# Adaptive-norm layer with S5 scan, retention, gated branches and squared-ReLU MLP

A Trainium2 kernel in Tile, and a series of changes to it. Each change is traced through the code, then its result is given.

The kernel runs one layer over four super-blocks of 512 prompt rows, with the sample rows carried through super-block 1. `fetch` streams weights by DMA into `wraw` tiles, and `refill` splits each into a float32r pair, `whi` on ScalarE and `wlo` on GpSimd, held in a ring of five. `block` multiplies these pairs with split activations into `pd` banks of PSUM and hands each finished bank to an `evac` function, while generators advanced by `tick` interleave the S5, normalisation and modulation work, using `pm` banks. `setup` computes the first modulation rows and half of the first normalisation, and block `u` calls `mid` between its second and third weight units for the other half. Tile places the semaphores and gives out the slots, in code order within each tag.

## The inputs

The reference program's inputs, by name, type and shape:

~~~text
x_prompt: float32 [1, 2048, 1024]
x_sample: float32 [8, 8, 1024]
c_prompt: float32 [1, 1024]
c_sample: float32 [8, 1024]
state_ret: float32 [1, 8, 4, 128, 128]
state_ssm_re: float32 [1, 8, 32, 64]
state_ssm_im: float32 [1, 8, 32, 64]
w_ada: float32 [1, 1024, 6144]
b_ada: float32 [1, 6144]
norm1_g: float32 [1, 1024]
norm2_g: float32 [1, 1024]
w_in: float32 [1, 1024, 4608]
ssm_lambda_re: float32 [1, 32, 64]
ssm_lambda_im: float32 [1, 32, 64]
ssm_log_dt: float32 [1, 32]
ssm_b_re: float32 [1, 32, 64, 16]
ssm_b_im: float32 [1, 32, 64, 16]
ssm_c_re: float32 [1, 32, 16, 64]
ssm_c_im: float32 [1, 32, 16, 64]
ssm_d: float32 [1, 32, 16]
w_glu: float32 [1, 512, 512]
w_br: float32 [1, 512, 1024]
w_bs: float32 [1, 512, 1024]
w_out: float32 [1, 1024, 1024]
w_up: float32 [1, 1024, 4096]
w_down: float32 [1, 4096, 1024]
norm_f_g: float32 [1024]
~~~

## The kernel

This version passes the check below. Parts that the changes do not touch are left out, as marked.

~~~python
import math
from contextlib import ExitStack
import numpy as np
import concourse.bass as bass
import concourse.tile as tile
from concourse import mybir
from concourse._compat import with_exitstack
F32 = mybir.dt.float32
F32R = mybir.dt.float32r
I32 = mybir.dt.int32
AF = mybir.ActivationFunctionType
ALU = mybir.AluOpType
AX = mybir.AxisListType
P = 128
D = 1024
SB = 512
NSB = 4
SS = 1
H = 4
G = 32
EPS = 1e-6
RING, RAW = 5, 2
ADA_W = 6 * D
SPLITS = dict(q=0, k=512, v=1024, g=1536, u=2048, gr0=2560, gr1=3072, gs0=3584, gs1=4096)
# ... lines 25 to 62 left out
def raw_ap(t, offset, ap):
    return bass.AP(tensor=t.tensor, offset=t.offset + offset, ap=ap)
class Layer:
    def __init__(self, tc, es, i, o):
        self.tc, self.nc, self.i, self.o = tc, tc.nc, i, o
        pool = lambda name, bufs, **k: es.enter_context(tc.tile_pool(name=name, bufs=bufs, **k))
# ... lines 69 to 79 left out
    def unit(self, name, dt=F32, shape=(P, 4, 512)):
        return self.up.tile(list(shape), dt, tag="u", name=name)
    def work(self, name, shape, dt=F32):
        n = int(np.prod(shape[1:]))
        assert n <= 1024
        if n <= 512:
            return self.w2.tile(list(shape), dt, tag="w2", name=name)
        return self.w4.tile(list(shape), dt, tag="w4", name=name)
    def small(self, name, n, p=P):
        return self.sm.tile([p, n], F32, tag="s", name=name)
    def bank(self, name, shape):
        return self.pm.tile(list(shape), F32, tag="pm", name=name)
    def spawn(self, gen, wait=0):
        f = [gen, wait]
        self.fillers.append(f)
        if not wait:
            self.step(f)
        return f
    def step(self, f):
        try:
            f[1] = next(f[0]) or 1
        except StopIteration:
            self.fillers.remove(f)
    def tick(self):
        for f in list(self.fillers):
            f[1] -= 1
            if f[1] <= 0:
                self.step(f)
    def finish(self, *fs):
        while any(f in self.fillers for f in fs):
            self.tick()
    def views(self, name):
# ... lines 112 to 122 left out
        elif name[:2] == "up":
            w, c0, nk = i["w_up"], 512 * int(name[2]), 8
        else:
            g, h = int(name[2]), "ab".index(name[3])
            w, c0, nk = i["w_down"][:, 512 * g:512 * g + 512, :], 512 * h, 4
        w = w[0].rearrange("(k p) n -> p k n", p=P)
        return [w[:, 2 * u:2 * u + 2, c0:c0 + 512] for u in range(nk // 2)]
    def plan(self, names):
        self.names = list(names)
        self.stream = [(n, v) for n in names for v in self.views(n)]
        self.fetched, self.split, self.used = 0, 0, 0
        self.rawq, self.wq = {}, {}
        self.at = 0
    def fetch(self):
        if self.fetched < len(self.stream):
            t = self.raw.tile([P, 2, 512], F32, name="wraw")
            self.nc.sync.dma_start(t, self.stream[self.fetched][1])
            self.rawq[self.fetched] = t
            self.fetched += 1
    def refill(self):
        nc = self.nc
        if self.split < len(self.stream):
            raw = self.rawq.pop(self.split)
            hi = self.ring.tile([P, 2, 512], F32R, name="whi")
            lo = self.ring.tile([P, 2, 512], F32R, name="wlo")
            nc.scalar.activation(hi, raw, AF.Copy)
            nc.gpsimd.tensor_sub(lo, raw, hi)
            self.wq[self.split] = (hi, lo)
            self.split += 1
        self.fetch()
    def weight(self, name):
        assert self.stream[self.used][0] == name, (self.stream[self.used][0], name)
        self.used += 1
        return self.wq.pop(self.used - 1)
    def block(self, name, kind, src, evac=None, sample=None, order="k", mid=None):
        nc = self.nc
        assert self.names[self.at] == name, (self.names[self.at], name)
        self.at += 1
        nu = sum(1 for n, _ in self.stream[self.used:self.used + 4] if n == name)
        nk = 2 * nu
        if order != "jd":
            banks = [self.pd.tile([P, 512], F32, tag="pd", name=f"pd_{name}") for _ in range(4)] if kind else []
            sb = self.bank(f"ps_{name}", [P, 512]) if sample else None
        def products(k, j, w, kk, cols):
            hi, lo = w
            if kind == "T":
                a = slice(j * P, j * P + P)
                xh, xl = src(k, j)
                xh, xl = xh[:, cols], xl[:, cols]
                mm = [(hi[:, kk, a], xh), (hi[:, kk, a], xl), (lo[:, kk, a], xh)]
            else:
                xh, xl = src(k, j)
                mm = [(xh, hi[:, kk]), (xh, lo[:, kk]), (xl, hi[:, kk])]
            for z, (a, b) in enumerate(mm):
                nc.tensor.matmul(banks[j][:, cols], a, b, start=(k == 0 and z == 0),
                                 stop=(k == nk - 1 and z == 2))
        def sample_products(k, w, kk):
            st = sample[0](k)
            m = st.shape[-1]
            for z in range(2):
                nc.tensor.matmul(sb[:m], st, w[z][:, kk], start=(k == 0 and z == 0),
                                 stop=(k == nk - 1 and z == 1))
        full = slice(0, 512)
        due = getattr(self, "due", False)
        if order == "k":
            for u in range(nu):
                w = self.weight(name)
                for j in range(4 if kind else 0):
                    for kk in range(2):
                        products(2 * u + kk, j, w, kk, full)
                    if u == nu - 1:
                        evac(j, banks[j])
                    if due and j == 0:
                        self.refill()
                        due = False
                    self.tick()
                if sample:
                    for kk in range(2):
                        sample_products(2 * u + kk, w, kk)
                    if u == nu - 1:
                        self.spawn(sample[1](sb))
                    if kind is None:
                        if due:
                            self.refill()
                        self.tick()
                due = True
                if mid and u == nu // 2 - 1:
                    mid()
            self.due = due
            return
        ws = [self.weight(name) for u in range(nu)]
        if due:
            self.refill()
        self.due = False
        if order == "jd":
            ws += [self.weight(name[:3] + "b") for _ in range(2)]
            self.at += 1
            for j in range(4):
                for d in range(2):
                    bk = self.pd.tile([P, 512], F32, tag="pd", name=f"pd_{name}")
                    for u in range(nu):
                        for kk in range(2):
                            xh, xl = src(2 * u + kk, j)
                            hi, lo = ws[2 * d + u]
                            for z, (a, w) in enumerate(((xh, hi[:, kk]), (xh, lo[:, kk]), (xl, hi[:, kk]))):
                                nc.tensor.matmul(bk, a, w, start=(u + kk + z == 0), stop=(2 * u + kk + z == 5))
                        if u == nu - 1:
                            evac(j, bk, d)
                        self.tick()
                        if j == 3 and not sample:
                            self.refill()
            if sample:
                for d in range(2):
                    sb = self.bank(f"ps_{name}", [P, 512])
                    for u in range(nu):
                        for kk in range(2):
                            for z in range(2):
                                nc.tensor.matmul(sb, sample[0](2 * u + kk), ws[2 * d + u][z][:, kk],
                                                 start=(u + kk + z == 0), stop=(u + kk + z == 3))
                        self.tick()
                        self.refill()
                    self.spawn(sample[1](sb, d))
            return
        if order == "j":
            for j in range(4):
                for u in range(nu):
                    for kk in range(2):
                        products(2 * u + kk, j, ws[u], kk, full)
                    if u == nu - 1:
                        evac(j, banks[j])
                    self.tick()
                    if j == 3 and not sample:
                        self.refill()
        else:
            for h in range(2):
                for u in range(nu):
# ... lines 259 to 274 left out
    def rsqrt(self, v, n, p=P):
        nc = self.nc
        y = self.small("y", n, p)
        t = self.small("t", n, p)
        nc.vector.tensor_scalar(y.bitcast(I32), v.bitcast(I32), -0.5, 1597463007.0, op0=ALU.mult, op1=ALU.add)
        for _ in range(3):
            nc.vector.tensor_mul(t, v, y)
            nc.vector.tensor_mul(t, t, y)
            nc.vector.tensor_scalar(t, t, -0.5, 1.5, op0=ALU.mult, op1=ALU.add)
            nc.vector.tensor_mul(y, y, t)
        return y
    def row_rstd(self, x, p=P):
        nc = self.nc
        ss = self.small("ss", 2, p)
        for h in range(2):
            junk = self.work("junk", [p, 512])
            nc.scalar.activation(junk, x[:, 512 * h:512 * h + 512], AF.Square, accum_out=ss[:, h:h + 1])
        yield 1
        v = self.small("v", 1, p)
        nc.vector.tensor_scalar(v, ss[:, 0:1], ss[:, 1:2], 1.0 / D, op0=ALU.add, op1=ALU.mult)
        nc.vector.tensor_scalar(v, v, EPS, None, op0=ALU.add)
        return self.rsqrt(v, 1, p)
    def now(self, gen):
        while True:
            try:
                next(gen)
            except StopIteration as e:
                return e.value
    def norm_t(self, x, s, b, hh, hl, j, xn=None):
        nc = self.nc
        r = yield from self.row_rstd(x)
# ... lines 306 to 317 left out
        for q in range(2):
            self.norm_out(pts[q], q, s, b, hh, hl, j)
            yield 1
    def norm_out(self, pt, q, s, b, hh, hl, j):
        nc = self.nc
        m = self.work("m", [P, 4, P])
        for a in range(4):
            k = 4 * q + a
            nc.vector.tensor_scalar(m[:, a], pt[:, a], s[:, k:k + 1], b[:, k:k + 1], op0=ALU.mult, op1=ALU.add)
        c = slice(j * P, j * P + P)
        nc.scalar.activation(hh[q][:, :, c], m, AF.Copy)
        nc.gpsimd.tensor_sub(hl[q][:, :, c], m, hh[q][:, :, c])
# ... lines 330 to 343 left out
    def split_sample(self, st, m):
        nc = self.nc
        nc.scalar.activation(st[:, :, 0:64], m, AF.Copy)
        nc.vector.tensor_sub(st[:, :, 64:P], m, st[:, :, 0:64])
    def sample_t(self, x, n, name):
        pt = self.bank(name, [P, n, 64])
        for k in range(n):
            self.nc.tensor.transpose(pt[:, k], x[:, k * P:k * P + P], self.ident[:64, :64])
        return pt
    def sample_sum(self, sb):
        t = self.work("st", [64, 512])
        self.nc.scalar.activation(t, sb[64:P], AF.Copy)
        self.nc.vector.tensor_add(t, t, sb[0:64])
        return t
    def setup(self):
        nc, i = self.nc, self.i
        cst = self.const
        V = nc.vector
        dma = nc.sync.dma_start
        self.c = c = cst.tile([P, C_N], F32, name="cpk")
# ... lines 364 to 366 left out
        dma(c, i["cpk"])
        self.ident = c[:, C_ID:C_ID + P]
        self.mask = c[:, C_MASK:C_MASK + P]
        self.modd = self.dram.tile([9, ADA_W], F32, name="modd")
        self.usc = self.dram.tile([512, 512], F32, name="usc")
        self.usc2 = self.dram.tile([512, 64], F32, name="usc2")
        self.ysc = self.dram.tile([512, 512], F32, name="ysc")
        self.ysc2 = self.dram.tile([512, 64], F32, name="ysc2")
        self.s5c = self.dram.tile([8, P, 2048], F32, name="s5c")
        self.modT = cst.tile([P, 48, 9], F32, name="modT")
        self.s1 = cst.tile([P, 8, 9], F32, name="s1")
        self.s2 = cst.tile([P, 8, 9], F32, name="s2")
        self.gT = cst.tile([P, 2, 8], F32, name="gT")
        self.R = cst.tile([P, H, P], F32, name="R")
        self.cT = cst.tile([P, 8, 41], F32R, name="cT")
# ... lines 382 to 386 left out
        def load(n):
            for a in range(2):
                dma(wa[2 * n + a], wv[:, 4 * a:4 * a + 4, 512 * n:512 * n + 512])
        xu = [self.unit("x0", shape=(P, 2, D)) for _ in range(2)]
        ba = self.unit("ba", shape=(9, 2048))
        load(0)
        self.x_rows(xu[0][:, 0], 0, 0)
        dma(ba, raw_ap(i["b_ada"], 0, [[0, 9], [1, 2048]]))
        self.x_rows(xu[0][:, 1], 0, 1)
        load(2)
        for j in range(2, 4):
            self.x_rows(xu[1][:, j - 2], 0, j)
        self.fetch()
        load(1)
        self.fetch()
        load(3)
        th = self.work("th", [9, D])
        nc.scalar.activation(th, cc, AF.Tanh, scale=0.5)
        V.scalar_tensor_tensor(th, th, 1.0, cc, op0=ALU.add, op1=ALU.mult)
        V.tensor_scalar(th, th, 0.5, None, op0=ALU.mult)
        pt = self.bank("pt", [P, 8, 9])
        for k in range(8):
            nc.tensor.transpose(pt[:, k], th[:, k * P:k * P + P], self.ident[:9, :9])
        pg = self.bank("pg", [P, 16])
        nc.tensor.transpose(pg, gn, self.ident[:16, :16])
        z = self.unit("z", shape=(P, 8, 41))
        V.memset(z, 0.0)
        V.tensor_copy(self.cT, z)
        V.tensor_copy(z[:, :, 0:9], pt)
        nc.scalar.activation(self.cT[:, :, 0:9], z[:, :, 0:9], AF.Copy)
        V.tensor_sub(self.cT[:, :, 32:41], z[:, :, 0:9], self.cT[:, :, 0:9])
        V.tensor_copy(self.gT.rearrange("p a k -> p (a k)"), pg)
        V.memset(self.R, 0.0)
        self.hh = [self.unit("hh", F32R) for _ in range(2)]
        self.hl = [self.unit("hl", F32R) for _ in range(2)]
        x = [xu[j // 2][:, j % 2] for j in range(4)]
        def ada(n):
            pa = self.bank(f"ps_ada{n}", [P, 512])
            for k in range(8):
                nc.tensor.matmul(pa[:9], z[:, k, 0:9], wa[2 * n + k // 4][:, k % 4], start=(k == 0), stop=(k == 7))
            self.mod_out(n, pa[0:9], ba[:, 512 * n:512 * n + 512])
        def turn(q, j):
            pt = self.bank("pt", [P, 4, P])
            for a in range(4):
                k = 4 * q + a
                nc.tensor.transpose(pt[:, a], x[j][:, k * P:k * P + P], self.ident)
            return pt
        def half(q):
            ada(q)
            if q == 0:
                for j in range(2):
                    r = self.now(self.row_rstd(x[j]))
                    V.tensor_scalar(x[j], x[j], r, None, op0=ALU.mult)
            pts = [turn(q, j) for j in range(2)]
            ada(2 + q)
            self.scales(2 + q)
            for j in range(4):
                if q == 0 and j > 1:
                    r = self.now(self.row_rstd(x[j]))
                    V.tensor_scalar(x[j], x[j], r, None, op0=ALU.mult)
                if j > 1:
                    pts.append(turn(q, j))
                self.norm_out(pts[j], q, self.s1[:, :, 0], self.modT[:, 0:8, 0], self.hh, self.hl, j)
        half(0)
        self.late_setup = self.s5_setup()
        next(self.late_setup)
        for _ in range(RING):
            self.refill()
        return lambda: half(1)
    def mod_out(self, n, p, bias):
        nc = self.nc
        t = self.work("mt", [9, 512])
        nc.vector.tensor_add(t, p, bias)
        if n in (4, 5, 10, 11):
            nc.sync.dma_start(self.modd[:, 512 * n:512 * n + 512], t)
        pt = self.bank("ptm", [P, 4, 9])
        for a in range(4):
            nc.tensor.transpose(pt[:, a], t[:, a * P:a * P + P], self.ident[:9, :9])
        nc.vector.tensor_copy(self.modT[:, 4 * n:4 * n + 4], pt)
    def scales(self, n):
        V = self.nc.vector
        s, g = (self.s1, 0) if n < 4 else (self.s2, 1)
        k = slice(4 * (n % 2), 4 * (n % 2) + 4)
        V.tensor_scalar(s[:, k], self.modT[:, 4 * n:4 * n + 4], 1.0, None, op0=ALU.add)
        V.tensor_mul(s[:, k], s[:, k], self.gT[:, g, k, None].to_broadcast([P, 4, 9]))
    def ada(self, n):
        nc, i = self.nc, self.i
        def evac(sb):
            t = self.work("mt", [9, 512])
            bi = self.work("bi", [9, 512])
            nc.sync.dma_start(bi, raw_ap(i["b_ada"], 512 * n, [[0, 9], [1, 512]]))
            nc.scalar.activation(t, sb[32:41], AF.Copy)
            yield 2
            nc.vector.tensor_add(t, t, bi)
            nc.vector.tensor_add(t, t, sb[0:9])
            if n in (4, 5, 10, 11):
                nc.sync.dma_start(self.modd[:, 512 * n:512 * n + 512], t)
            yield 1
            pt = self.bank("pt", [P, 4, 9])
            for a in range(4):
                nc.tensor.transpose(pt[:, a], t[:, a * P:a * P + P], self.ident[:9, :9])
            yield 1
            nc.vector.tensor_copy(self.modT[:, 4 * n:4 * n + 4], pt)
            if n in (8, 9):
                self.scales(n)
        self.block(f"ada{n}", None, None, sample=(lambda k: self.cT[:, k], evac))
    def mod_row(self, t, n, p=P):
        if p == P:
            src = raw_ap(self.modd, n * D, [[0, P], [1, D]])
        else:
            src = raw_ap(self.modd, ADA_W + n * D, [[0, 8], [ADA_W, 8], [1, D]])
        self.nc.sync.dma_start(t, src)
    def s5_setup(self):
        nc, i = self.nc, self.i
        cst = self.const
        V = nc.vector
        self.cs5 = cs5 = cst.tile([P, 5, G], F32, name="cs5")
        self.carry = cst.tile([P, G], F32, name="carry")
        self.g0 = cst.tile([P, G], F32, name="g0")
        W = self.unit("s5w", shape=(P, 32, 64))
        cnt = [0]
        def new():
            cnt[0] += 1
            return W[:, cnt[0] - 1]
# ... lines 511 to 516 left out
        bc = self.unit("s5bc", shape=(P, 4, G, 16))
        Bb, Bs, Cn, Cs = (bc[:, a] for a in range(4))
        for a, (x0, x1) in ((0, ("ssm_b_re", "ssm_b_im")), (1, ("ssm_b_im", "ssm_b_re"))):
            nc.sync.dma_start(bc[0:64, a], i[x0][0].rearrange("g p m -> p g m"))
# ... lines 521 to 525 left out
        dcol = cst.tile([P, G], F32, name="dcol")
        V.memset(dcol, 0.0)
        nc.sync.dma_start(dcol[112:P], i["ssm_d"][0].rearrange("g m -> m g"))
        yield
        V.memset(self.carry, 0.0)
        V.memset(self.g0, 0.0)
        pl = self.bank("pl", [P, 2, G])
        for a in range(2):
            nc.tensor.transpose(pl[:, a], lam[:, 2 * a:2 * a + 2].rearrange("g a p -> g (a p)"), self.ident[:G, :G])
        l2 = new()
        V.tensor_copy(l2, pl.rearrange("p a g -> p (a g)"))
# ... lines 537 to 640 left out
        yield
        pr, pi, vr, vs = (pw[:, 256 * a:256 * a + 256].rearrange("p (g d) -> p g d", d=8) for a in range(4))
        V.tensor_copy(pr[:, :, 0], br[:, lo])
        V.tensor_copy(pi[:, :, 0], bi[:, lo])
        for n in (1, 2, 4):
            sh = [P, G, n]
            ar, ai = pr[:, :, 0:n], pi[:, :, 0:n]
            er = pr[:, :, n - 1:n].to_broadcast(sh)
            ei = pi[:, :, n - 1:n].to_broadcast(sh)
            q1, q2 = t1[:, :, 0:n], t2[:, :, 0:n]
            V.tensor_mul(q1, ar, er)
# ... lines 652 to 654 left out
            V.tensor_mul(q2, ai, er)
            V.tensor_add(pi[:, :, n:2 * n], q1, q2)
        V.memset(vr[:, :, 7], 1.0)
        V.memset(vs[:, :, 7], 0.0)
        for e in range(7):
            V.tensor_copy(vr[:, :, e], pr[:, :, 6 - e])
            V.tensor_copy(vs[:, :, e], pi[:, :, 6 - e])
        V.tensor_scalar(vs[0:64], vs[0:64], -1.0, None, op0=ALU.mult)
        yield
        Ca = self.unit("s5ca", shape=(P, G, 64))
        Sa = self.unit("s5sa", shape=(P, G, 64))
        tm = [self.unit("s5tm", shape=(P, 2, G, 32)) for _ in range(2)]
        V.memset(Ca[:, :, 0], 1.0)
        V.memset(Sa[:, :, 0], 0.0)
        V.tensor_copy(Ca[:, :, 1], co[:, G:])
        V.tensor_copy(Sa[:, :, 1], s[:, G:])
        er, ei = r, z
        for n in (2, 4, 8, 16, 32):
            e1r, e1i = Ca[:, :, n // 2], Sa[:, :, n // 2]
            q1, q2 = t1[:, :, 0], t2[:, :, 0]
            V.tensor_mul(q1, e1r, e1r)
            V.tensor_mul(q2, e1i, e1i)
            V.tensor_sub(er[:, 0:G], q1, q2)
            V.scalar_tensor_tensor(ei[:, 0:G], e1r, 2.0, e1i, op0=ALU.mult, op1=ALU.mult)
            sh = [P, G, n]
            b0, b1 = er[:, 0:G, None].to_broadcast(sh), ei[:, 0:G, None].to_broadcast(sh)
            for eng, m, x0, x1, op, dst in ((V, tm[0], b0, b1, ALU.subtract, Ca), (nc.gpsimd, tm[1], b1, b0, ALU.add, Sa)):
                q1, q2 = m[:, 0, :, 0:n], m[:, 1, :, 0:n]
                eng.tensor_tensor(q1, Ca[:, :, 0:n], x0, op=ALU.mult)
                eng.tensor_tensor(q2, Sa[:, :, 0:n], x1, op=ALU.mult)
                eng.tensor_tensor(dst[:, :, n:2 * n], q1, q2, op=op)
        V.tensor_scalar(Sa[0:64], Sa[0:64], -1.0, None, op0=ALU.mult)
        yield
        for a, t in ((1536, Ca), (1792, Sa)):
            nc.sync.dma_start(self.s5c.rearrange("s p n -> p s n")[:, :, a:a + 256],
                              t.rearrange("p (s g) c -> p s (g c)", s=8))
        k0 = pw[:, 1536:2048].rearrange("p (g m) -> p g m", m=16)
        V.tensor_mul(k0, self.c[:, None, C_L0:C_L0 + 16].to_broadcast(bsh), dcol[:, :, None].to_broadcast(bsh))
        yield 2
        sh = [P, 4, 8, 16]
        for st in range(8):
            g4 = slice(4 * st, 4 * st + 4)
            if st % 2 == 0:
                pk = self.unit("s5pk", shape=(P, 2, 2, 4, P))
            bx = self.unit("s5bx", shape=(P, 4, 512))
            bv, bt, bu, bw = (bx[:, a].rearrange("p (g e m) -> p g e m", g=4, m=16) for a in range(4))
            w1 = pk[:, st % 2, 0]
            m1 = pk[:, st % 2, 1].rearrange("p g (t m) -> p g t m", m=16)
            V.tensor_mul(bv, Bb[:, g4, None, :].to_broadcast(sh), vr[:, g4, :, None].to_broadcast(sh))
            nc.gpsimd.tensor_mul(bt, Bs[:, g4, None, :].to_broadcast(sh), vs[:, g4, :, None].to_broadcast(sh))
            nc.gpsimd.tensor_mul(m1, Cn[:, g4, None, :].to_broadcast(sh), pr[:, g4, :, None].to_broadcast(sh))
            V.tensor_mul(bu, Cs[:, g4, None, :].to_broadcast(sh), pi[:, g4, :, None].to_broadcast(sh))
            yield 1
            V.tensor_add(bv, bv, bt)
            nc.gpsimd.tensor_sub(m1, m1, bu)
            yield 2
            pw1 = self.bank("pw1", [P, 4, P])
            pk0 = self.bank("pk0", [P, 4, 16])
            for g in range(4):
                b1 = bx[:, 0, g * P:g * P + P]
                nc.tensor.transpose(pw1[:, g], b1, self.ident)
                nc.tensor.matmul(pk0[:, g], b1, Cn[:, 4 * st + g], start=True, stop=True)
            yield 1
            nc.scalar.activation(w1, pw1, AF.Copy)
            V.tensor_add(k0[:, g4], k0[:, g4], pk0)
            if st % 2:
                nc.sync.dma_start(self.s5c[st - 1:st + 1, :, 0:1024].rearrange("s p n -> p s n"),
                                  pk.rearrange("p s a g q -> p s (a g q)"))
            yield 1
            if st % 4 == 3:
                h = st // 4
                kk = self.unit("s5kk", shape=(P, 4, 4, 8, 16))
                for t in range(8):
                    pt = self.bank("pk1", [P, 256])
                    nc.tensor.matmul(pt, self.c[:, C_ID + 16 * (7 - t):C_ID + 16 * (7 - t) + P],
                                     k0[:, 16 * h:16 * h + 16].rearrange("p g m -> p (g m)"), start=True, stop=True)
                    nc.scalar.activation(kk.rearrange("p s g t m -> p (s g) t m")[:, :, t],
                                         pt.rearrange("p (g m) -> p g m", m=16), AF.Copy)
                    yield 1
                nc.sync.dma_start(self.s5c[4 * h:4 * h + 4, :, 1024:1536].rearrange("s p n -> p s n"),
                                  kk.rearrange("p s g t m -> p s (g t m)"))
    def s5(self, b, pace=6):
        nc = self.nc
        V = nc.vector
        smp = b == SS
        W = 72 if smp else 64
        cs5 = self.cs5
        usrc = self.usc.rearrange("(g m) (s c) -> s m g c", m=16, s=8)
        ydst = self.ysc.rearrange("(g m) (s c) -> s m g c", m=16, s=8)
        if smp:
# ... lines 745 to 748 left out
            XS = hs[:, 256:512].rearrange("p (g b) -> p g b", b=8)
# ... lines 750 to 755 left out
            for a in range(2):
                nc.tensor.transpose(ph[:, a], sv[:, a].rearrange("q h p -> q (h p)"), self.ident)
            yield 1
            V.tensor_copy(hs[:, 0:256], ph.rearrange("p a q -> p (a q)"))
        def step(st, UT):
            st4 = st % 4
            g0 = 4 * st
            g4 = slice(g0, g0 + 4)
            pk = self.unit("s5p", shape=(P, 2048))
            nc.sync.dma_start(pk, self.s5c[st])
            w1, m1, kk = (pk[:, 512 * a:512 * a + 512].rearrange("p (g q) -> p g q", g=4) for a in range(3))
            C, S = (pk[:, 1536 + 256 * a:1792 + 256 * a].rearrange("p (g c) -> p g c", g=4) for a in range(2))
            yield 4
            px = self.bank("px", [P, 4, W])
            for g in range(4):
                nc.tensor.matmul(px[:, g], w1[:, g], UT[:, 4 * st4 + g], start=True, stop=True)
            yield 1
            tp = self.unit("s5t", shape=(P, 2048))
            t1, t2, Gt = (tp[:, 256 * a:256 * a + 256].rearrange("p (g c) -> p g c", g=4) for a in range(3))
            Hp, q = (tp[:, 768 + 288 * a:768 + 288 * a + 4 * W].rearrange("p (g c) -> p g c", g=4) for a in range(2))
            Y = UT[:, 4 * st4:4 * st4 + 4]
            X = px[:, :, 0:64]
# ... lines 778 to 807 left out
        UT = []
# ... lines 809 to 862 left out
    def retention(self, b, q, k, v, g, rh, rl):
        nc = self.nc
        V = nc.vector
        c = self.c
        sp = lambda t, n: t[:, n * P:n * P + P]
        def chunk(n):
            R = self.R
# ... lines 870 to 916 left out
    def head_rstd(self, sq, od, od2, p):
        V = self.nc.vector
        ms = self.small("ms", H, p)
        V.tensor_reduce(ms, sq[:p], axis=AX.X, op=ALU.add)
        V.tensor_mul(ms, ms, od2)
        V.tensor_scalar(ms, ms, EPS, None, op0=ALU.add)
        f = self.rsqrt(ms, H, p)
        V.tensor_mul(f, f, od)
        return f
    def retention_sample(self, z, st):
        nc = self.nc
        V = nc.vector
# ... lines 929 to 960 left out
        def load(b):
            rts[b] = self.work("rt", [P, 2, H, P])
            nc.sync.dma_start(rts[b][:, 0], self.i["state_ret"][0, b].rearrange("h d e -> d h e"))
# ... lines 964 to 988 left out
        f = self.head_rstd(t, c[:, C_SOD:C_SOD + H], c[:, C_SOD2:C_SOD2 + H], 64)
        V.tensor_mul(o, po, f[:, :, None].to_broadcast([64, H, P]))
        V.tensor_mul(o, o, gn)
        yield 3
# ... lines 993 to 995 left out
    def x_rows(self, t, b, j):
        src = raw_ap(self.i["x_prompt"], (b * SB + P * j) * D, [[D, 8], [8 * D, 16], [1, D]])
        return self.nc.sync.dma_start(t, src)
    def xs_rows(self, t):
        self.nc.sync.dma_start(t, raw_ap(self.i["x_sample"], 0, [[D, 8], [8 * D, 8], [1, D]]))
    def ln1(self, b):
        self.hh = [self.unit("hh", F32R) for _ in range(2)]
        self.hl = [self.unit("hl", F32R) for _ in range(2)]
        xu = [self.unit("xu", shape=(P, 2, D)) for _ in range(2)]
        for j in range(4):
            self.x_rows(xu[j // 2][:, j % 2], b, j)
        if b == SS:
            self.hS = self.unit("hS", F32R, shape=(P, 8, P))
            xs = self.unit("xs", shape=(64, D))
            self.xs_rows(xs)
        yield 4
        fs = []
        for j in range(4):
            fs.append(self.spawn(self.norm_t(xu[j // 2][:, j % 2], self.s1[:, :, 0], self.modT[:, 0:8, 0],
                                             self.hh, self.hl, j, xu[j // 2][:, j % 2])))
            yield 6
        if b == SS:
            fs.append(self.spawn(self.norm_sample(xs, self.s1, self.modT[:, 0:8], self.hS)))
        while any(f in self.fillers for f in fs):
            yield 1
    def run(self):
        names = []
        late = iter(range(4, 12))
        for b in range(NSB):
            for n in ("u", "q", "k", "v", "g", "gr0", "gs0", "gr1", "gs1"):
                names.append(n)
                if b == 0 and n != "gs1":
                    names.append(f"ada{next(late)}")
            names += ["glu", "br0", "br1", "bs0", "bs1", "wo0", "wo1"]
            for g in range(9):
                if g < 8:
                    names.append(f"up{g}")
                if g > 0:
                    names += [f"dn{g - 1}a", f"dn{g - 1}b"]
        self.plan(names)
        self.mid = self.setup()
        late = iter(range(4, 12))
        for b in range(NSB):
            self.super_block(b, late)
        self.finish(*self.fillers)
    def super_block(self, b, late):
        nc = self.nc
        V = nc.vector
        c = self.c
        smp = b == SS
        hh, hl = self.hh, self.hl
        srcT = lambda h, l: (lambda k, j: (h[k // 4][:, k % 4], l[k // 4][:, k % 4]))
        srcN = lambda h, l: (lambda k, j: (h[k // 4][:, k % 4, j * P:j * P + P], l[k // 4][:, k % 4, j * P:j * P + P]))
        def more_ada():
            if b == 0:
                n = next(late, None)
                if n is not None:
                    self.ada(n)
        S = lambda st, ev: (lambda k: st[:, k], ev) if smp else None
        hS = zS = None
        if smp:
            hS = self.hS
            zS = self.unit("zS", shape=(64, 4, 512))
            gaS = self.dram.tile([64, 4, 512], F32, name="gaS")
        def ev_u(j, p):
            t = self.work("ue", [P, 512])
            nc.scalar.activation(t.rearrange("p (s n c) -> p n s c", s=8, n=4),
                                 p.rearrange("p (n s c) -> p n s c", s=8, n=4), AF.Copy)
            nc.sync.dma_start(self.usc[j * P:j * P + P], t)
        def ev_us(sb):
            t = self.sample_sum(sb)
            yield 2
            pt = self.sample_t(t, 4, "pus")
            yield 1
            t2 = self.work("ust", [P, 4, 64])
            V.tensor_copy(t2, pt)
            nc.sync.dma_start(self.usc2.rearrange("(f p) n -> p f n", p=P), t2)
        rot = self.unit("rot", shape=(P, 2, 512))
        nc.sync.dma_start(rot, self.i["rot"][b])
        if b == 0:
            s5 = self.spawn(self.late_setup, 2)
        self.block("u", "T", srcT(hh, hl), ev_u, S(hS, ev_us), mid=None if b else self.mid)
        if b:
            s5 = self.spawn(self.s5(b), 8)
        more_ada()
        qU, kU = self.unit("qU"), self.unit("kU")
        def ev_rot(dst):
            def f(j, p):
                t = self.work("rt2", [P, 512])
                V.tensor_mul(dst[:, j], p, rot[:, 0])
                V.tensor_mul(t[0:64], p[64:P], rot[64:P, 1])
                V.tensor_mul(t[64:P], p[0:64], rot[0:64, 1])
                nc.gpsimd.tensor_add(dst[:, j], dst[:, j], t)
            return f
        def ev_z(a):
            def f(sb):
                t = self.sample_sum(sb)
                if a < 3:
                    V.tensor_copy(zS[:, a], t)
                else:
                    nc.scalar.activation(zS[:, a], t, AF.Tanh, scale=0.5)
                    V.scalar_tensor_tensor(zS[:, a], zS[:, a], 1.0, t, op0=ALU.add, op1=ALU.mult)
                return
                yield
            return f
        self.block("q", "T", srcT(hh, hl), ev_rot(qU), S(hS, ev_z(0)))
        more_ada()
        self.block("k", "T", srcT(hh, hl), ev_rot(kU), S(hS, ev_z(1)))
        more_ada()
        if b == 0:
# ... lines 1106 to 1108 left out
        def ev_v(j, p):
            V.tensor_mul(vU[:, j].rearrange("p (h e) -> p h e", h=H), p.rearrange("p (h e) -> p h e", h=H),
                         c[:, C_VD:C_VD + H, None].to_broadcast([P, H, P]))
        def ev_g(j, p):
            nc.scalar.activation(gU[:, j], p, AF.Tanh, scale=0.5)
            V.scalar_tensor_tensor(gU[:, j], gU[:, j], 1.0, p, op0=ALU.add, op1=ALU.mult)
        self.block("v", "N", srcN(hh, hl), ev_v, S(hS, ev_z(2)))
        more_ada()
        self.block("g", "N", srcN(hh, hl), ev_g, S(hS, ev_z(3)))
        more_ada()
        self.finish(s5)
# ... lines 1120 to 1127 left out
        def ev_gate(n):
            def f(j, p):
                nc.scalar.activation(gate[n][:, j], p, AF.Tanh, scale=0.5)
            return f
        def ev_gS(a):
            def f(sb):
                t = self.sample_sum(sb)
                nc.scalar.activation(t, t, AF.Tanh, scale=0.5)
                nc.sync.dma_start(gaS[:, a], t)
                return
                yield
            return f
# ... lines 1140 to 1161 left out
        def ev_glu(j, p):
            t = self.work("tg", [P, 512])
            nc.scalar.activation(t, p, AF.Tanh, scale=0.25)
            V.scalar_tensor_tensor(t, t, 1.0, gw[:, j], op0=ALU.add, op1=ALU.mult)
            nc.scalar.activation(sh[:, j], t, AF.Copy)
            nc.gpsimd.tensor_sub(sl[:, j], t, sh[:, j])
        def ev_gluS(sb):
            t = self.sample_sum(sb)
            nc.scalar.activation(t, t, AF.Tanh, scale=0.25)
            yield 2
            pt = self.sample_t(t, 4, "pgs")
            yield 1
            V.scalar_tensor_tensor(gws, pt, 1.0, gws, op0=ALU.add, op1=ALU.mult)
            self.split_sample(smS, gws)
        one = lambda h, l: (lambda k, j: (h[:, k], l[:, k]))
        self.block("glu", "T", one(gh, gl), ev_glu, S(geS, ev_gluS))
        def ev_br(d):
            def f(j, p):
                V.scalar_tensor_tensor(gate[f"gr{d}"][:, j], gate[f"gr{d}"][:, j], 1.0, p, op0=ALU.add, op1=ALU.mult)
            return f
# ... lines 1182 to 1206 left out
        def ev_bs(d):
            def f(j, p):
                t = self.work("tb", [P, 512])
                V.scalar_tensor_tensor(t, gate[f"gs{d}"][:, j], 1.0, p, op0=ALU.add, op1=ALU.mult)
                V.tensor_add(t, t, gate[f"gr{d}"][:, j])
                nc.scalar.activation(mh[d][:, j], t, AF.Copy)
                nc.gpsimd.tensor_sub(ml[d][:, j], t, mh[d][:, j])
            return f
# ... lines 1215 to 1224 left out
        def ev_wo(d):
            def f(j, p):
                t = self.work("tw", [P, 512])
                e = slice(512 * d, 512 * d + 512)
                x = x1[j // 2][:, j % 2]
                V.scalar_tensor_tensor(t, p, 0.125, gt1[:, e], op0=ALU.mult, op1=ALU.mult)
                V.tensor_add(x[:, e], x[:, e], t)
                if d:
                    self.spawn(self.norm_t(x, self.s2[:, :, 0], self.modT[:, 24:32, 0], h2h, h2l, j))
            return f
# ... lines 1235 to 1242 left out
        def ev_woS(d):
            def f(sb):
                t = self.sample_sum(sb)
                e = slice(512 * d, 512 * d + 512)
                V.scalar_tensor_tensor(t, t, 0.125, g1S[:, e], op0=ALU.mult, op1=ALU.mult)
                V.tensor_add(x1S[:, e], x1S[:, e], t)
                if d:
                    yield from self.norm_sample(x1S, self.s2, self.modT[:, 24:32], h2S)
            return f
# ... lines 1252 to 1255 left out
        def ev_up(g):
            def f(j, p):
                t, t2 = self.work("tu", [P, 512]), self.work("tv", [P, 512])
                nc.scalar.activation(t, p, AF.Relu)
                V.tensor_mul(t2, t, p)
                nc.scalar.activation(act[g][0][:, j], t2, AF.Copy)
                nc.gpsimd.tensor_sub(act[g][1][:, j], t2, act[g][0][:, j])
            return f
        def ev_upS(g):
            def f(sb):
                t = self.sample_sum(sb)
                V.scalar_tensor_tensor(t, t, 0.0, t, op0=ALU.max, op1=ALU.mult)
                yield 2
                pt = self.sample_t(t, 4, "pas")
                yield 1
                self.split_sample(actS[g], pt)
            return f
        def ev_dn(g, d=None):
            def f(j, p, d=d):
                a = acc[j // 2][:, j % 2, 512 * d:512 * d + 512]
                if g == 0:
                    nc.scalar.activation(a, p, AF.Copy)
                else:
                    V.tensor_add(a, a, p)
                if g == 7 and d == 1:
                    self.spawn(self.output(b, j, acc[j // 2][:, j % 2], x1[j // 2][:, j % 2], gt2))
            return f
        def ev_dnS(g, d=None):
            def f(sb, d=d):
                t = self.sample_sum(sb)
                a = accS[:, 512 * d:512 * d + 512]
                if g == 0:
                    V.tensor_copy(a, t)
                else:
                    V.tensor_add(a, a, t)
                if g == 7 and d == 1:
                    yield from self.output_sample(accS, x1S)
                return
                yield
# ... lines 1295 to 1324 left out
    def output(self, b, j, acc, x1, gt2):
        nc = self.nc
        nc.vector.tensor_mul(acc, acc, gt2[:, 0])
        yield 1
        nc.gpsimd.tensor_add(acc, acc, x1)
        yield 2
        r = yield from self.row_rstd(acc)
        yield 1
        nc.vector.scalar_tensor_tensor(acc, acc, r, gt2[:, 1], op0=ALU.mult, op1=ALU.mult)
        nc.sync.dma_start(raw_ap(self.o[0], (b * SB + P * j) * D, [[D, 8], [8 * D, 16], [1, D]]), acc)
# ... lines 1335 to 1349 left out
def tile_layer(ctx, tc, ins, outs):
    k = Layer(tc, ctx, ins, outs)
    k.run()
_INS = ['x_prompt', 'x_sample', 'c_prompt', 'c_sample', 'state_ret', 'state_ssm_re', 'state_ssm_im', 'w_ada', 'b_ada',
        'norm1_g', 'norm2_g', 'w_in', 'ssm_lambda_re', 'ssm_lambda_im', 'ssm_log_dt', 'ssm_b_re', 'ssm_b_im',
        'ssm_c_re', 'ssm_c_im', 'ssm_d', 'w_glu', 'w_br', 'w_bs', 'w_out', 'w_up', 'w_down', 'norm_f_g']
_OUTS = [((1, 2048, 1024), 'float32'), ((8, 8, 1024), 'float32'), ((1, 1, 4, 128, 128), 'float32'),
         ((1, 1, 32, 64), 'float32'), ((1, 1, 32, 64), 'float32'), ((1, 8, 4, 128, 128), 'float32'),
         ((1, 8, 32, 64), 'float32'), ((1, 8, 32, 64), 'float32')]
def _build(arrays_by_name):
    import concourse.bacc as _bacc
    nc = _bacc.Bacc("TRN2", target_bir_lowering=False, num_devices=1)
    arrays, ins, outs = {}, {}, []
    for name, a in arrays_by_name.items():
        arrays[f"in_{name}_dram"] = a
        ins[name] = nc.dram_tensor(f"in_{name}_dram", a.shape, mybir.dt.from_np(a.dtype), kind="ExternalInput").ap()
    for i, (shape, dtype) in enumerate(_OUTS):
        outs.append(nc.dram_tensor(f"out_{i}_dram", shape, mybir.dt.from_np(np.dtype(dtype)), kind="ExternalOutput").ap())
    with tile.TileContext(nc) as tc:
        tile_layer(tc, ins, outs)
    return nc, arrays
def kernel(**inputs):
    from concourse.bass_utils import run_bass_kernel_spmd as _run
    a = {name: np.ascontiguousarray(inputs[name]) for name in _INS}
    a["cpk"], a["rot"] = _constants()
    nc, arrays = _build(a)
    r = _run(nc, [arrays], core_ids=[0])
    return tuple(r.results[0][f"out_{i}_dram"] for i in range(len(_OUTS)))
~~~

## The check

Each version is built for the chip and then run in the instruction-level simulator with its race detector on. The run must end, and the outputs must be finite and agree with the reference within bounds. A version can fail by a data race (a PSUM bank conflict among them), a semaphore race, a deadlock, NaN or inf, wrong values, a read of memory that it has not written, or a refusal by the build. The simulator fills memory that was never written with NaN and refuses most reads of bytes that still belong to an earlier tile. Tile gives a tile its slot at its first write; tiles of one tag take their slots in the order in which the code first writes them, while other ready work may be reordered; a deadlock over slots is found when the kernel is built.

## Change 1, to the kernel above

~~~diff
--- before.py
+++ after.py
@@ -459,7 +459,7 @@
         nc.vector.tensor_add(t, p, bias)
         if n in (4, 5, 10, 11):
             nc.sync.dma_start(self.modd[:, 512 * n:512 * n + 512], t)
-        pt = self.bank("ptm", [P, 4, 9])
+        pt = self.pd.tile([P, 4, 9], F32, tag="pd", name="ptm")
         for a in range(4):
             nc.tensor.transpose(pt[:, a], t[:, a * P:a * P + P], self.ident[:9, :9])
         nc.vector.tensor_copy(self.modT[:, 4 * n:4 * n + 4], pt)
~~~

The change takes the PSUM tile `ptm` in `mod_out` from the `pd` tag of `self.pd` instead of from `self.bank`. Two things are to be checked: whether the `ptm` tiles of `half(0)` give their `pd` slots back without waiting on block `u`, and whether `ptm` can get a `pd` slot when `half(1)` runs as `mid` while block `u` holds its four banks.

In `half(0)`, `ada(0)` and `ada(2)` each call `mod_out`, so two `ptm` tiles take `pd` slots before block `u` has written a bank. Each is read only by `nc.vector.tensor_copy(self.modT[:, 4 * n:4 * n + 4], pt)`, which needs nothing from block `u`. Both slots come back, so the first place holds.

Block `u` has four units over k = 0 to 7 and calls `mid()` after unit 1. Its unit 0 has already written all four tiles of `banks`, which fill the `pd` tag: the line that sizes its pool is left out, and its slots are taken as the four that one block needs. Tiles of one tag are first written in code order, so the `ptm` of `ada(1)` must wait for a bank before its transposes can start.

A bank is freed by `evac(j, banks[j])` in unit 3, after the products for k = 4 to 7. Those read `hh[1]` and `hl[1]`, which `norm_out` writes with q = 1 from columns 4 to 7 of `modT`. Those columns are copied from that same `ptm`. The circle is closed, no `pd` slot is freed again, and later refills stall because units 2 and 3, and the units behind them, keep their ring slots.

Verdict: it deadlocks.

Result: the version deadlocked.

~~~text
DeadlockException: Deadlock detected!
Tile whi_810 (needed by I-812, InstActivation from kernel.py::148) is waiting for a slot of tag 'whi' (without tag= or offset=, a tile's tag is its name) of pool 'ring' (bufs=5); all of that tag's slots are held by whi_374, whi_380, whi_386, whi_495, whi_709.
Tile wraw_814 (needed by I-815, InstDMACopy from kernel.py::139) is waiting for a slot of tag 'wraw' (without tag= or offset=, a tile's tag is its name) of pool 'raw' (bufs=2); all of that tag's slots are held by wraw_499, wraw_713.
Tile ptm_630 (needed by I-631, InstMatmult from kernel.py::464) is waiting for a slot of tag 'pd' of pool 'pd' (bufs=4); all of that tag's slots are held by pd_u_394, pd_u_395, pd_u_396, pd_u_397.
If the tiles on a line above must be live at the same time, raise bufs= for their tag or give some of them another tag.
[cut]
~~~

## Change 2, to the kernel above

~~~diff
--- before.py
+++ after.py
@@ -139,14 +139,17 @@
             self.nc.sync.dma_start(t, self.stream[self.fetched][1])
             self.rawq[self.fetched] = t
             self.fetched += 1
-    def refill(self):
+    def refill(self, keep=False):
         nc = self.nc
         if self.split < len(self.stream):
             raw = self.rawq.pop(self.split)
             hi = self.ring.tile([P, 2, 512], F32R, name="whi")
             lo = self.ring.tile([P, 2, 512], F32R, name="wlo")
-            nc.scalar.activation(hi, raw, AF.Copy)
-            nc.gpsimd.tensor_sub(lo, raw, hi)
+            a = nc.scalar.activation(hi, raw, AF.Copy)
+            l = nc.gpsimd.tensor_sub(lo, raw, hi)
+            if keep:
+                self.tc.keep_in_program_order(a)
+                self.tc.keep_in_program_order(l)
             self.wq[self.split] = (hi, lo)
             self.split += 1
         self.fetch()
@@ -154,7 +157,7 @@
         assert self.stream[self.used][0] == name, (self.stream[self.used][0], name)
         self.used += 1
         return self.wq.pop(self.used - 1)
-    def block(self, name, kind, src, evac=None, sample=None, order="k", mid=None):
+    def block(self, name, kind, src, evac=None, sample=None, order="k"):
         nc = self.nc
         assert self.names[self.at] == name, (self.names[self.at], name)
         self.at += 1
@@ -206,8 +209,6 @@
                             self.refill()
                         self.tick()
                 due = True
-                if mid and u == nu // 2 - 1:
-                    mid()
             self.due = due
             return
         ws = [self.weight(name) for u in range(nu)]
@@ -396,10 +397,10 @@
         load(2)
         for j in range(2, 4):
             self.x_rows(xu[1][:, j - 2], 0, j)
-        self.fetch()
         load(1)
-        self.fetch()
         load(3)
+        for _ in range(RAW):
+            self.fetch()
         th = self.work("th", [9, D])
         nc.scalar.activation(th, cc, AF.Tanh, scale=0.5)
         V.scalar_tensor_tensor(th, th, 1.0, cc, op0=ALU.add, op1=ALU.mult)
@@ -421,7 +422,7 @@
         self.hl = [self.unit("hl", F32R) for _ in range(2)]
         x = [xu[j // 2][:, j % 2] for j in range(4)]
         def ada(n):
-            pa = self.bank(f"ps_ada{n}", [P, 512])
+            pa = self.pd.tile([P, 512], F32, tag="pd", name=f"ps_ada{n}")
             for k in range(8):
                 nc.tensor.matmul(pa[:9], z[:, k, 0:9], wa[2 * n + k // 4][:, k % 4], start=(k == 0), stop=(k == 7))
             self.mod_out(n, pa[0:9], ba[:, 512 * n:512 * n + 512])
@@ -431,35 +432,32 @@
                 k = 4 * q + a
                 nc.tensor.transpose(pt[:, a], x[j][:, k * P:k * P + P], self.ident)
             return pt
-        def half(q):
+        for q in range(2):
             ada(q)
             if q == 0:
-                for j in range(2):
+                for j in range(4):
                     r = self.now(self.row_rstd(x[j]))
                     V.tensor_scalar(x[j], x[j], r, None, op0=ALU.mult)
-            pts = [turn(q, j) for j in range(2)]
+                pts = [turn(q, j) for j in range(4)]
+            else:
+                for _ in range(2):
+                    self.refill(True)
             ada(2 + q)
             self.scales(2 + q)
             for j in range(4):
-                if q == 0 and j > 1:
-                    r = self.now(self.row_rstd(x[j]))
-                    V.tensor_scalar(x[j], x[j], r, None, op0=ALU.mult)
-                if j > 1:
-                    pts.append(turn(q, j))
-                self.norm_out(pts[j], q, self.s1[:, :, 0], self.modT[:, 0:8, 0], self.hh, self.hl, j)
-        half(0)
+                pt = turn(q, j) if q else pts[j]
+                self.norm_out(pt, q, self.s1[:, :, 0], self.modT[:, 0:8, 0], self.hh, self.hl, j)
+        for _ in range(RING - 2):
+            self.refill(True)
         self.late_setup = self.s5_setup()
         next(self.late_setup)
-        for _ in range(RING):
-            self.refill()
-        return lambda: half(1)
     def mod_out(self, n, p, bias):
         nc = self.nc
         t = self.work("mt", [9, 512])
         nc.vector.tensor_add(t, p, bias)
         if n in (4, 5, 10, 11):
             nc.sync.dma_start(self.modd[:, 512 * n:512 * n + 512], t)
-        pt = self.bank("ptm", [P, 4, 9])
+        pt = self.pd.tile([P, 4, 9], F32, tag="pd", name="ptm")
         for a in range(4):
             nc.tensor.transpose(pt[:, a], t[:, a * P:a * P + P], self.ident[:9, :9])
         nc.vector.tensor_copy(self.modT[:, 4 * n:4 * n + 4], pt)
@@ -1033,7 +1031,7 @@
                 if g > 0:
                     names += [f"dn{g - 1}a", f"dn{g - 1}b"]
         self.plan(names)
-        self.mid = self.setup()
+        self.setup()
         late = iter(range(4, 12))
         for b in range(NSB):
             self.super_block(b, late)
@@ -1074,7 +1072,7 @@
         nc.sync.dma_start(rot, self.i["rot"][b])
         if b == 0:
             s5 = self.spawn(self.late_setup, 2)
-        self.block("u", "T", srcT(hh, hl), ev_u, S(hS, ev_us), mid=None if b else self.mid)
+        self.block("u", "T", srcT(hh, hl), ev_u, S(hS, ev_us))
         if b:
             s5 = self.spawn(self.s5(b), 8)
         more_ada()
~~~

The change runs both halves of the first normalisation inside `setup`, drops `mid`, moves `ps_ada` and `ptm` to `pd`, and issues the first refills there under `keep_in_program_order`. Two things are to be checked: whether the pinned instructions of `refill(True)` wait only on work that can finish before them, and whether the four `pts` tiles can hold `pm` slots together until `norm_out` reads them.

`setup` calls `self.fetch()` `RAW` = 2 times and `self.refill(True)` 2 + (`RING` - 2) = 5 times. Refill n reads raw unit n, and its closing fetch brings unit n + 2 into the slot just read. The five pairs fit the five ring slots, so none waits for block `u` to release one. In front of the pinned instructions stands only work of `setup`, among it its loads, row statistics, transposes, `ada` calls, `norm_out` loops and the refills before them. The eight `pd` tiles of the `ada` calls are each emptied by the `tensor_add` or `tensor_copy` of `mod_out`, which needs no later tile. Every predecessor can finish, so strict program order holds no circle.

`pts = [turn(q, j) for j in range(4)]` takes `pm` tiles that `norm_out` reads after `scales(2)`. Between them stands `ada(2)`, whose `ps_ada2` and `ptm` both come from `pd`; `scales` touches only SBUF. Nothing on the way to `norm_out` asks for a `pm` slot, so the four tiles can wait and are then freed in order of j; if the tag had fewer slots, a later turn would wait for an earlier `norm_out`, which needs no later turn. The turns of q = 1 follow one by one, and `hh` and `hl` are complete before block `u` is written.

Verdict: it passes the check.

Result: the version passed the check.

## Change 3, on top of change 2

~~~diff
--- before.py
+++ after.py
@@ -463,10 +463,9 @@
         nc.vector.tensor_copy(self.modT[:, 4 * n:4 * n + 4], pt)
     def scales(self, n):
         V = self.nc.vector
-        s, g = (self.s1, 0) if n < 4 else (self.s2, 1)
-        k = slice(4 * (n % 2), 4 * (n % 2) + 4)
-        V.tensor_scalar(s[:, k], self.modT[:, 4 * n:4 * n + 4], 1.0, None, op0=ALU.add)
-        V.tensor_mul(s[:, k], s[:, k], self.gT[:, g, k, None].to_broadcast([P, 4, 9]))
+        s, o, g = (self.s1, 8, 0) if n == 3 else (self.s2, 32, 1)
+        V.tensor_scalar(s, self.modT[:, o:o + 8], 1.0, None, op0=ALU.add)
+        V.tensor_mul(s, s, self.gT[:, g, :, None].to_broadcast([P, 8, 9]))
     def ada(self, n):
         nc, i = self.nc, self.i
         def evac(sb):
~~~

The change makes `scales` compute all eight columns in one call, for `s1` when `n == 3` and for `s2` otherwise, and leaves its callers as they are. Two things are to be checked: whether every call, from `setup` and from `ada`, finds all eight `modT` columns it reads already written, and whether `s1[:, 0:4]` is written before `norm_out` reads it for `q = 0`.

`modT` is filled four columns at a time, `self.modT[:, 4 * n:4 * n + 4]`, by `mod_out` and by the `evac` of `ada`. In `setup`, q = 0 runs `ada(0)` and `ada(2)`, which write columns 0 to 3 and 8 to 11, and then calls `self.scales(2 + q)` with n = 2. As n is not 3, that call takes `self.s2` with `o` = 32 and reads columns 32 to 39. These belong to n = 8 and 9, whose `ada` blocks run in super-block 0, after `setup`. The first `V.tensor_scalar` of `scales(2)` thus reads unwritten bytes. `scales(8)` has the same fault for columns 36 to 39; `scales(3)` and `scales(9)` find theirs written.

For q = 0, `norm_out` reads columns 0 to 3 of `s1`. They are now written only by `scales(3)`, in the q = 1 pass, after that loop. This is a second fault, and it would spoil `hh[0]` on a chip too. It is met later: `scales(2)` stands before that loop, and its read of `modT` waits for no writer, while `norm_out` needs its transposes first.

Verdict: it reads memory that it has not written, or goes out of bounds.

Result: the version read memory that it had not written, or went out of bounds.

~~~text
RuntimeError: Attempt to read data for sbuf tensor modT_95 (id: 8) accessed memory that's uninitialized
~~~

## Change 4, to the kernel above

~~~diff
--- before.py
+++ after.py
@@ -487,7 +487,7 @@
                 nc.tensor.transpose(pt[:, a], t[:, a * P:a * P + P], self.ident[:9, :9])
             yield 1
             nc.vector.tensor_copy(self.modT[:, 4 * n:4 * n + 4], pt)
-            if n in (8, 9):
+            if n == 9:
                 self.scales(n)
         self.block(f"ada{n}", None, None, sample=(lambda k: self.cT[:, k], evac))
     def mod_row(self, t, n, p=P):
~~~

The change makes the `evac` of `ada` call `scales` for `n == 9` only, instead of for 8 and 9. Two things are to be checked: whether the `modT` columns that `scales(9)` reads are written before that call, and whether all eight columns of `s2` are written before `norm_t` and `norm_sample` read them.

In `evac`, `nc.vector.tensor_copy(self.modT[:, 4 * n:4 * n + 4], pt)` stands directly before the test. For n = 9 it writes columns 36 to 39 of `modT`, and `scales(9)` reads the same slice, `self.modT[:, 4 * n:4 * n + 4]`. Tile orders the read behind the write, so the first place holds.

`scales` writes `s[:, k]` with `k = slice(4 * (n % 2), 4 * (n % 2) + 4)`. For n = 9 that is columns 4 to 7 of `s2`. Columns 0 to 3 belong to n = 8, whose call is gone. The calls from `half` pass 2 and 3, and `n < 4` sends those to `s1`. Four of the eight columns of `s2` are therefore left unwritten.

In super-block 0, `ev_wo` with d = 1 spawns `norm_t` with `self.s2[:, :, 0]`, which passes it on to `norm_out`. There `s[:, k:k + 1]` with `k = 4 * q + a` takes columns 0 to 3 when q = 0, so that first use reads unwritten memory. `norm_sample` belongs to super-block 1 and comes later. A chip would scale half of the features by leftover bytes.

Verdict: it reads memory that it has not written, or goes out of bounds.

Result: the version read memory that it had not written, or went out of bounds.

~~~text
RuntimeError: Attempt to read data for sbuf tensor s2_97 (id: 10) accessed memory that's uninitialized
~~~
